# A change to a kernel

A Trainium2 kernel in Tile. Each change is traced through the code before it is run; then its result is given, and at the end why.

## The inputs

From the reference program:

~~~python
D_MODEL = 1024
BATCH = 1
SEQ = 1024
DEPTH = 1
GRID_W = 64
HEAD_DIM = 64
N_HEADS_DIL = 8
N_HEADS_NA = 8
WIDTH_DIL = N_HEADS_DIL * HEAD_DIM
WIDTH_NA = N_HEADS_NA * HEAD_DIM
DIL_PATTERNS = ((128, 1), (512, 4), (2048, 16))
QUERY_BLOCK = 64
NA_ROWS_MAX = 8
NA_COLS = 16
T5_BUCKETS = 32
T5_MAX_DISTANCE = 1024
D_FF = 2816
CONV_WIDTH = 3
RMS_EPS = 1e-6
IN_SPLITS = (WIDTH_DIL, WIDTH_DIL, WIDTH_DIL, WIDTH_NA, WIDTH_NA, WIDTH_NA, D_MODEL, D_MODEL)
IN_COLS = sum(IN_SPLITS)
kernel_name = "hybrid_dilated_neighbourhood_gated_encoder"
_drawn_inputs = setup_inputs
def setup_inputs(seed: int = 0) -> dict:
    key = jax.random.key(seed)
    ks = jax.random.split(key, 20)
    f32 = jnp.float32
    nrm = lambda k, shape, s: (jax.random.normal(k, shape, f32) * s)
    return {
        "x": nrm(ks[0], (BATCH, SEQ, D_MODEL), 1.0),
        "c": nrm(ks[1], (BATCH, D_MODEL), 1.0),
        "w_ada": nrm(ks[2], (DEPTH, D_MODEL, 6 * D_MODEL), D_MODEL ** -0.5),
        "b_ada": nrm(ks[3], (DEPTH, 6 * D_MODEL), 0.02),
        "g_mix": 1.0 + nrm(ks[4], (DEPTH, D_MODEL), 0.02),
        "w_in": nrm(ks[5], (DEPTH, D_MODEL, IN_COLS), D_MODEL ** -0.5),
        "rel_bias": nrm(ks[6], (T5_BUCKETS, N_HEADS_DIL), 0.5),
        "na_rpb": nrm(ks[7], (DEPTH, N_HEADS_NA, 2 * NA_ROWS_MAX - 1, 2 * NA_COLS - 1), 0.5),
        "w_branch_dil": nrm(ks[8], (DEPTH, WIDTH_DIL, D_MODEL), WIDTH_DIL ** -0.5),
        "w_branch_na": nrm(ks[9], (DEPTH, WIDTH_NA, D_MODEL), WIDTH_NA ** -0.5),
        "w_out": nrm(ks[10], (DEPTH, D_MODEL, D_MODEL), D_MODEL ** -0.5),
        "g_ffn": 1.0 + nrm(ks[11], (DEPTH, D_MODEL), 0.02),
        "w_up": nrm(ks[12], (DEPTH, D_MODEL, 2 * D_FF), D_MODEL ** -0.5),
        "conv_w": nrm(ks[13], (DEPTH, CONV_WIDTH, 2 * D_FF), CONV_WIDTH ** -0.5),
        "conv_b": nrm(ks[14], (DEPTH, 2 * D_FF), 0.01),
        "w_down": nrm(ks[15], (DEPTH, D_FF, D_MODEL), D_FF ** -0.5),
        "g_final": 1.0 + nrm(ks[16], (D_MODEL,), 0.02),
    }
def setup_inputs(seed=0):
    import zlib
    import numpy as np
    out = dict(_drawn_inputs(seed))
    spreads = {}
    factors = {'g_mix': 8.0, 'g_ffn': 4.053, 'conv_b': 21.502, 'g_final': 8.289}
    for name, (base, spread) in spreads.items():
        noise = np.random.default_rng([zlib.crc32(name.encode()), seed]).standard_normal(out[name].shape)
        drawn = base * np.exp(spread * noise) if base else spread * noise
        out[name] = __import__('jax').numpy.asarray(drawn.astype(out[name].dtype))
    for name, factor in factors.items():
        out[name] = (out[name] * factor).astype(out[name].dtype)
    return out
~~~

## The kernel

This version passes the check below. Parts that the changes do not touch are left out, as marked.

~~~python
import contextlib
import math
import itertools
import numpy as np
import concourse.bass as bass
from concourse import mybir
FT = mybir.dt.float32
FR = mybir.dt.float32r
AF = mybir.ActivationFunctionType
OP = mybir.AluOpType
PSUM = bass.MemoryType.PSUM
DRAM = bass.MemoryType.DRAM
S = 1024
D = 1024
KT = 8
FF = 22
EPS = 1e-6
NEG = -1e30
BIG = 3.0e38
G = 3
NA_T0 = (0, 2, 6, 10)
NA_NC = (6, 8, 8, 6)
def hybrid_encoder(tc, xT, c, w_ada, small, w_in, w_v, p1_bias, p23_bias, na_bias, ln2_mult, ident, w_br, w_out,
                   w_up, w_down, out):
    nc = tc.nc
    act, dve, pool, pe, sp = nc.scalar, nc.vector, nc.gpsimd, nc.tensor, nc.sync
    const = tc.alloc_tile_pool(name="const", bufs=1)
    wpool = tc.alloc_tile_pool(name="w", bufs=2)
    dram = tc.alloc_tile_pool(name="scr", bufs=1, space=DRAM)
    def f(ap):
        return ap.bitcast(FT)
    idt = const.tile([128, 128], FT, name="idt")
    sp.dma_start(idt, ident)
    sm = const.tile([128, 248], FT, name="sm")
    cs = const.tile([128, KT], FT, name="cs")
    sp.dma_start(cs, c)
    ones = const.tile([128, 1], FT, name="ones")
    dve.memset(ones, 1.0)
    ada = const.tile([128, 48], FT, name="ada")
    am1 = const.tile([128, KT], FT, name="am1")
    am2 = const.tile([128, KT], FT, name="am2")
    b_ada, g_mix, g_ffn, g_fin = sm[:, 0:48], sm[:, 48:56], sm[:, 56:64], sm[:, 64:72]
    conv = sm[:, 72:248].rearrange("p (j m) -> p j m", j=4)
    def split(raw, hi, lo, lo_eng):
        act.activation(hi, raw, AF.Copy)
        lo_eng.tensor_tensor(lo, raw, f(hi), OP.subtract)
    def w_load(src):
        raw = wpool.tile([128, KT, 128], FT, name="wraw")
        sp.dma_start(raw, src)
        return raw
    def w_split(raw, lo_eng):
        hi = wpool.tile([128, KT, 128], FR, name="whi")
        lo = wpool.tile([128, KT, 128], FR, name="wlo")
        split(raw, hi, lo, lo_eng)
        return hi, lo
    def weights(src, lo_eng):
        return w_split(w_load(src), lo_eng)
    def product(psum, w, moving, k0=0, n=KT, ks=None):
        whi, wlo = w
        for k in ks or range(n):
            mhi, mlo = moving(k)
            pe.matmul(psum, whi[:, k0 + k], mhi, start=k == 0, stop=False)
            pe.matmul(psum, whi[:, k0 + k], mlo, start=False, stop=False)
            pe.matmul(psum, wlo[:, k0 + k], mhi, start=False, stop=k == n - 1)
    halves = [slice(0, 512), slice(512, 1024)]
    hpool = tc.alloc_tile_pool(name="h", bufs=1, side="right")
    h = {}
    def add_sums(pcol, sq, first, last, n=4):
        for t in range(n):
            pe.matmul(pcol[:, t:t + 1], sq[:, t * 128:(t + 1) * 128], ones, start=first and t == 0,
                      stop=last and t == n - 1, skip_group_check=True)
    def rstd_of(pcol, n):
        r = wpool.tile([128, KT], FT, name="rs", bufs=2)
        dve.tensor_scalar(r[:, :n], pcol[:, :n], 1.0 / D, EPS, OP.mult, OP.add)
        act.activation(r[:, :n], r[:, :n], AF.Sqrt)
        dve.reciprocal(r[:, :n], r[:, :n])
        return r
    def bcast(r, psum_pool, tag, n=4):
        pb = psum_pool.tile([128, 512], FT, name="pbc", tag=tag)
        for t in range(n):
            pe.transpose(pb[:, t * 128:(t + 1) * 128], r[:, t:t + 1].to_broadcast([128, 128]), idt)
        return pb
    def h_tile(dtype=FR):
        return hpool.tile([128, 512], dtype, name="h", bufs=32)
    xpool = tc.alloc_tile_pool(name="xs", bufs=4, side="right", reuse_waits="tile")
    def x_tile():
        return xpool.tile([128, S], FT, name="x")
    va_s = dram.tile([S, 512], FT, name="vas")
    va_b = dram.tile([9, 128, 512], FT, name="vab")
    vb_c = dram.tile([S, 512], FT, name="vbc")
    vb_s = [dram.tile([64 * n, 512], FT, name=f"vb{cb}") for cb, n in enumerate(NA_NC)]
    g_scr = dram.tile([16, 128, S], FT, name="gs")
    o_scr = [dram.tile([4, 128, S], FT, name=n) for n in ("oa", "ob")]
    tpool = tc.alloc_tile_pool(name="tv", bufs=1, reuse_waits="tile")
    early = tc.alloc_tile_pool(name="early", bufs=1, reuse_waits="tile")
    ps = tc.alloc_tile_pool(name="ps0", bufs=1, space=PSUM, reuse_waits="tile")
    def t16(tag, dtype=FR):
        return tpool.tile([128, KT, 512], dtype, name=tag)
    def small_tile():
        return early.tile([128, 512], FT, name="mt", bufs=6)
    def stage():
        return ps.tile([128, 512], FT, name="st", bufs=2)
    def ada_sums(parts, pa=None, stop=True):
        first = pa is None
        pa = stage() if first else pa
        for i, (w, col) in enumerate(parts):
            for m in range(4):
                pe.matmul(pa[:, m:m + 1], w[:, m * 128:(m + 1) * 128], col, start=first and i + m == 0,
                          stop=stop and i == len(parts) - 1 and m == 3, skip_group_check=True)
        return pa
    def ada_rows(rows, ts, acc=None):
        for t in ts:
            if acc is None:
                acc = small_tile()
                dve.tensor_scalar(acc, rows[t], cs[:, t:t + 1], None, OP.mult)
            else:
                dve.scalar_tensor_tensor(acc, rows[t], cs[:, t:t + 1], acc, OP.mult, OP.add)
        return acc
    def ada_load(j, tag):
        if tag:
            tile = t16(tag, FT)
            tiles = [tile[:, t:t + 2] for t in range(0, KT, 2)]
        else:
            tiles = [x_tile().rearrange("p (a b) -> p a b", a=2) for _ in range(4)]
        for i, t in enumerate(tiles):
            sp.dma_start(t, w_ada[j][:, 2 * i:2 * i + 2])
        return [t[:, i] for t in tiles for i in range(2)]
    def ada_bias(c0, pa):
        cc = slice(c0, c0 + 4)
        dve.tensor_tensor(ada[:, cc], pa[:, :4], b_ada[:, cc], OP.add)
    def x_load(hf):
        x = []
        for kp in range(4):
            t = x_tile() if hf == 0 else wpool.tile([128, S], FT, name=("whi", "wlo")[kp % 2])
            sp.dma_start(t.rearrange("p (a b) -> p a b", a=2), xT[hf, kp])
            x += [t[:, 512 * i:512 * i + 512] for i in range(2)]
        return x
    def squares(x, engines):
        accs = []
        for k in range(KT):
            sq = small_tile()
            act.activation(sq, x[k], AF.Square)
            if k % 4:
                engines[k // 4].tensor_tensor(accs[-1], accs[-1], sq, OP.add)
            else:
                accs.append(sq)
        return accs
    def norm_sums(accs):
        pcol = ps.tile([128, 512], FT, name="pc")
        add_sums(pcol, accs[0], True, False)
        add_sums(pcol, accs[1], False, True)
        return pcol
    def modulate(x, hf, ks, pb):
        last = ()
        for k in [*ks, None]:
            if k is not None:
                hi, lo = h[hf, k] = h_tile(), h_tile()
                t, b = stage(), ada[:, k:k + 1]
                dve.scalar_tensor_tensor(t, x[k], am1[:, k:k + 1], pb, OP.mult, OP.mult)
                act.activation(hi, t, AF.Identity, bias=b)
            if last:
                dve.scalar_tensor_tensor(*last, OP.add, OP.subtract)
            last = k is not None and (lo, t, b, f(hi))
    def warm(n):
        for _ in range(n):
            pe.matmul(idle, idt, idt, start=True, stop=True)
    def piece_bias(q, pa):
        cc = [t[:, 0:16].rearrange("p (j q i) -> p j q i", j=2, q=4)[:, :, q] for t in (ada, b_ada)]
        dve.tensor_tensor(cc[0], pa[:, :4].rearrange("p (j i) -> p j i", j=2), cc[1], OP.add)
        ks = slice(2 * q, 2 * q + 2)
        dve.scalar_tensor_tensor(am1[:, ks], cc[0][:, 1], 1.0, g_mix[:, ks], OP.add, OP.mult)
    v_raws = itertools.count()
    def v_load(br, kp):
        raw = wpool.tile([128, 2, 512], FT, name="wraw") if next(v_raws) % 4 < 2 else \
            early.tile([128, 2, 512], FT, name="vraw", bufs=2)
        sp.dma_start(raw, w_v[br, kp])
        return raw
    def v_split(raw, w, kp):
        for i in range(2):
            split(raw[:, i], w[0][:, 2 * kp + i], w[1][:, 2 * kp + i], pool)
    def v_products(w, hf, k, banks, ts=range(4)):
        hi, lo = w
        for t in ts:
            p = banks[t]
            hhi, hlo = (x[:, t * 128:t * 128 + 128] for x in h[hf, k])
            pe.matmul(p, hhi, hi[:, k], start=k == 0, stop=False, skip_group_check=True)
            pe.matmul(p, hhi, lo[:, k], start=False, stop=False, skip_group_check=True)
            pe.matmul(p, hlo, hi[:, k], start=False, stop=k == KT - 1, skip_group_check=True)
    def v_banks():
        return [ps.tile([128, 512], FT, name="pj", bufs=5) for _ in range(4)]
    def v_out(br, hf, banks):
        for t, p in enumerate(banks):
            vs = small_tile()
            act.activation(vs, p, AF.Copy)
            sp.dma_start((va_s, vb_c)[br][hf * 512 + t * 128:hf * 512 + t * 128 + 128], vs)
    def va_chunks(cc):
        v4 = va_s.rearrange("(r t) n -> r t n", r=4)[:, :, cc]
        for r in range(4):
            sp.dma_start(va_b[1:8, 32 * r:32 * r + 32, cc], v4[r, 16:240].rearrange("(j p) n -> j p n", p=32))
        for j, t0 in ((0, 0), (8, 240)):
            sp.dma_start(va_b[j, 0:64, cc].rearrange("(r p) n -> r p n", r=4), v4[:, t0:t0 + 16])
    sig = early.tile([128, KT], FT, name="sig")
    act.activation(sig, cs, AF.Sigmoid)
    dve.tensor_tensor(cs, cs, sig, OP.mult)
    pas = {}
    with tc.manual_schedule(engines={e.engine for e in (sp, act, dve, pool, pe)}):
# ... lines 207 to 210 left out
        rows[1] = ada_load(1, "b1")
        raws.append(v_load(0, 1))
        rows[2] = ada_load(2, "b2")
        raws += [v_load(0, kp) for kp in (2, 3)]
        rows[3] = ada_load(3, "t0")
        x.append(x_load(1))
        vw = [(t16("a0"), t16("a1"))]
        idle = ps.tile([128, 512], FT, name="pj", bufs=5)[:, :128]
# ... lines 219 to 231 left out
        for q in range(4):
# ... lines 233 to 235 left out
            if q < 3:
                v_split(raws[q + 1], vw[0], q + 1)
                acc = ada_rows(rows[q + 1], range(6))
                pa = ada_sums([(rows[q + 1][t], cs[:, t:t + 1]) for t in (6, 7)], stop=False)
            else:
                accs = squares(x[1], (dve, dve))
# ... lines 242 to 245 left out
        raws = [v_load(1, kp) for kp in range(4)]
        vw.append((t16("b1"), t16("b2")))
        rows = {4: ada_load(4, "t0"), 5: ada_load(5, None)}
        pcol = norm_sums(accs)
# ... lines 250 to 255 left out
        for n in range(24):
            g, k = divmod(n, 8)
            br, hf = ((1, 0), (0, 1), (1, 1))[g]
            if k == 0:
                v_out(*old)
                banks = v_banks()
                old = br, hf, banks
            if n == 17:
                va_chunks(slice(0, 512))
            v_products(vw[br], hf, k, banks)
            if n == 0:
                pb = bcast(r, ps, "pc")
# ... lines 268 to 270 left out
            if n in (5, 6):
                qk_raw.append(w_load(w_in[4 * (n - 5)]))
            i = n // 2 - 2
            if n % 2 == 0 and 0 <= i < 8:
# ... lines 275 to 280 left out
            if n == 12:
                qk_w = [w_split(qk_raw[i], pool) for i in range(2)]
        v_out(*old)
    dve.scalar_tensor_tensor(am2, ada[:, 32:40], 1.0, g_ffn, OP.add, OP.mult)
    ps.release()
    early.release()
    tpool.release()
    xpool.release()
    qkpool = tc.alloc_tile_pool(name="qk", bufs=3, reuse_waits="tile")
    ps_g = tc.alloc_tile_pool(name="psg", bufs=2, space=PSUM, reuse_waits="tile")
    def qk_tiles(br, pr, ws=None):
        qt, kt = ((0, 4), (12, 16))[br]
        qs = [qkpool.tile([128, S], FR, name="qs") for _ in range(2)]
        ks = [qkpool.tile([128, S], FR, name="ks") for _ in range(2)]
        kl = [qkpool.tile([128, S], FR, name="kl") for _ in range(2)]
        qb = []
        def q_half(hf, w, p=None):
            cols = halves[hf]
            if p is None:
                p = ps_g.tile([128, 512], FT, name="pj")
                if br == 0:
                    product(p, w, lambda k: h[hf, k])
                else:
                    q_windows(p, w, hf)
            for i in range(2):
                a, b = slice(64 * i, 64 * i + 64), slice(64 - 64 * i, 128 - 64 * i)
                d, pp = qs[i][:, cols], p
                if br:
                    d = qs[i].rearrange("p (v r t) -> p v r t", v=64, r=4)[:, :, 2 * hf:2 * hf + 2]
                    pp = p.rearrange("p (r v t) -> p v r t", r=2, v=64)
                act.activation(d[a], pp[a], AF.Copy)
                dve.tensor_tensor(d[b], pp[a], f(d[a]), OP.subtract)
        def q_windows(p, w, hf):
            whi, wlo = w
            for k in range(KT):
                mhi, mlo = (t.rearrange("p (r w c t) -> p r c w t", r=2, w=16, c=4) for t in h[hf, k])
                for x, (ww, m) in enumerate(((whi, mhi), (whi, mlo), (wlo, mhi))):
                    for r in range(2):
                        pe.matmul(p[:, 256 * r:256 * r + 256], ww[:, k], m[:, r], start=k + x + r == 0,
                                  stop=k == KT - 1 and x == 2, skip_group_check=True)
        def q_blocks():
            for i in range(2):
                q = qkpool.tile([128, S], FR, name="qb", bufs=2)
                for r in range(4):
                    pool.tensor_scalar(q.rearrange("p (b r j) -> p r b j", b=8, r=4)[:, r],
                                       f(qs[i][:, 256 * r:256 * r + 256]).rearrange("p (b j) -> p b j", b=8), 1.0, None,
                                       OP.mult)
                qb.append(q)
        def k_half(hf, w, p=None):
            cols = halves[hf]
            if p is None:
                p = ps_g.tile([128, 512], FT, name="pj")
                product(p, w, lambda k: h[hf, k])
            for i in range(2):
                a, b = slice(64 * i, 64 * i + 64), slice(64 - 64 * i, 128 - 64 * i)
                kh, ll, pp = ks[i][:, cols], kl[i][:, cols], p
                if br:
                    kh, ll = (t.rearrange("p (w t r) -> p r w t", w=16, t=16)[:, 2 * hf:2 * hf + 2]
                              for t in (ks[i], kl[i]))
                    pp = p.rearrange("p (r w t) -> p r w t", r=2, w=16)
                for x in (a, b):
                    act.activation(kh[x], pp[a], AF.Copy, scale=0.125)
                for x in (a, b):
                    dve.scalar_tensor_tensor(ll[x], pp[a], 0.125, f(kh[a]), OP.mult, OP.subtract)
        if ws:
            for hf in range(2):
                q_half(hf, ws[0])
                k_half(hf, ws[1])
            q_blocks()
        else:
            w = weights(w_in[qt + pr], pool)
            for hf in range(2):
                q_half(hf, w)
            if br == 0:
                q_blocks()
            w = weights(w_in[kt + pr], pool)
            for hf in range(2):
                k_half(hf, w)
        return qs, ks, kl, qb
    def va_load(head, vr):
        cc = slice(64 * head, 64 * head + 64)
        sp.dma_start(vr[:, 0:8], va_s.rearrange("(t p) n -> p t n", p=128)[:, :, cc])
        sp.dma_start(vr[:, 8:15], va_b[1:8].rearrange("j p n -> p j n")[:, :, cc])
        for x_, j in ((0, 0), (64, 8)):
            sp.dma_start(vr[x_:x_ + 64, 15], va_b[j, 0:64, cc])
    def vb_load(head, vr):
        cc = slice(64 * head, 64 * head + 64)
        for cb in range(4):
            n = NA_NC[cb]
            sp.dma_start(vr[:16 * n, 4 * cb:4 * cb + 4], vb_s[cb].rearrange("(g p) n -> p g n", g=4)[:, :, cc])
    def v_tile(load, head, parts):
        vv = sm_pool.tile([128, 16, 128], FR, name="vv")
        lo = vv[:, :, 64:128]
        load(head, f(lo))
        for m, cs_ in parts:
            act.activation(vv[:m, cs_, 0:64], f(lo[:m, cs_]), AF.Copy)
            pool.tensor_tensor(lo[:m, cs_], f(lo[:m, cs_]), f(vv[:m, cs_, 0:64]), OP.subtract)
        return vv
    def vb_chunks(cc):
        for cb in range(4):
            t0, n = NA_T0[cb], NA_NC[cb]
            for r in range(4):
                sp.dma_start(vb_s[cb].rearrange("(w t r) n -> r w t n", r=4, t=n)[r, :, :, cc],
                             vb_c[256 * r:256 * r + 256, cc].rearrange("(w t) n -> w t n", t=16)[:, t0:t0 + n])
    qk = qk_tiles(0, 0, qk_w)
    ps_l = tc.alloc_tile_pool(name="psl", bufs=2, space=PSUM, reuse_waits="tile")
    ps_a = tc.alloc_tile_pool(name="psa", bufs=2, space=PSUM, reuse_waits="tile")
    sm_pool = tc.alloc_tile_pool(name="sm", bufs=2, reuse_waits="tile")
    def finish_o(po, dst):
        act.activation(dst, po[64:128], AF.Copy)
        dve.tensor_tensor(dst, po[0:64], dst, OP.add)
    def block_chunks(b):
        if b == 0:
            return (16, None), 256
        if b == 7:
            return (None, 208), 0
        return (32 * b - 16, 32 * b + 16), 128
    def attend_dil(pr, qk, work):
        qs, ks, kl, qb = qk
        u = [work.tile([128, S], FT, name=n) for n in ("u1", "u23")]
        st = sm_pool.tile([128, 2, 4, 8], FT, name="st")
        for i in range(2):
            head = 2 * pr + i
            a = slice(64 * i, 64 * i + 64)
            bt = sm_pool.tile([128, 896], FT, name="bias", bufs=2)
            sp.dma_start(bt[:, 0:512], p1_bias[head])
            sp.dma_start(bt[:, 512:896], p23_bias[head])
            pool.tensor_tensor(bt[:, 512:896], bt[:, 512:896], lnm, OP.add)
            vv = v_tile(va_load, head, ((128, slice(0, 16)),))
            def window(t, t0, n=1):
                if t0 is None:
                    return t.rearrange("p (r x t) -> p x r t", r=4, x=16)[:, 0:16:15]
                return t.rearrange("p (r t) -> p r t", r=4)[:, :, t0:t0 + 32 * n].rearrange("p r (c t) -> p c r t", c=n)
            def softmax(d, bias, pp, mi, li):
                dve.tensor_tensor_reduce(pp, d, bias, -1.0, BIG, OP.add, OP.min, mi)
                act.activation(pp, pp, AF.Exp, bias=mi, scale=-1.0, accum_out=li)
            def split_t(pt):
                th, tl = work.tile([128, 512], FR, name="th", bufs=3), work.tile([128, 512], FR, name="tl", bufs=3)
                act.activation(th, pt, AF.Copy)
                dve.tensor_tensor(tl, pt, f(th), OP.subtract)
                return th, tl
            for r in range(4):
                s = ps_l.tile([128, 512], FT, name="S")
                P = sm_pool.tile([128, 2, 256], FT, name="P", bufs=5)
                for g in range(2):
                    d = s[:, 256 * g:256 * g + 256]
                    qc = slice(256 * r + 128 * g, 256 * r + 128 * g + 128)
                    kc = slice(256 * r, 256 * r + 256)
                    pe.matmul(d, qs[i][:, qc], ks[i][:, kc], start=True, stop=False)
                    pe.matmul(d, qs[i][:, qc], kl[i][:, kc], start=False, stop=True)
                    e = 2 * r + g
                    softmax(d, bt[:, 640 - 128 * g:896 - 128 * g], P[:, g], st[:, i, 2, e:e + 1], st[:, i, 3, e:e + 1])
                pt = ps_a.tile([128, 512], FT, name="T")
                for kc in range(2):
                    for g in range(2):
                        pe.transpose(pt[:, 256 * kc + 128 * g:256 * kc + 128 * g + 128],
                                     P[:, g, 128 * kc:128 * kc + 128], idt)
                tt = split_t(pt)
                if r % 2 == 0:
                    po = ps_a.tile([128, 512], FT, name="O")
                for kc in range(2):
                    for x_, t in enumerate(tt):
                        pe.matmul(po[:, 256 * (r % 2):256 * (r % 2) + 256], vv[:, 2 * r + kc],
                                  t[:, 256 * kc:256 * kc + 256], start=kc == 0 and x_ == 0, stop=kc == 1 and x_ == 1)
                if r % 2:
                    dst = u[1][a, 256 * r - 256:256 * r + 256]
                    finish_o(po, dst)
            at = {}
            po = [None, None]
            for n, bs in enumerate(((0, 7), (1, 2), (3, 4), (5, 6))):
                s = ps_l.tile([128, 512], FT, name="S")
                P = sm_pool.tile([128, 2, 256], FT, name="P", bufs=5)
                for x_, b in enumerate(bs):
                    (t0, t1), off = block_chunks(b)
                    d = s[:, 256 * x_:256 * x_ + 256]
                    mid = t0 is not None and t1 is not None
                    for dd, *keys in [(d, t0, 2)] if mid else [(d[:, 0:128], t0), (d[:, 128:256], t1)]:
                        pe.matmul(dd, qb[i][:, 128 * b:128 * b + 128], window(ks[i], *keys), start=True, stop=False)
                        pe.matmul(dd, qb[i][:, 128 * b:128 * b + 128], window(kl[i], *keys), start=False, stop=True)
                    softmax(d, bt[:, off:off + 256], P[:, x_], st[:, i, 0, b:b + 1], st[:, i, 1, b:b + 1])
                    at[b] = P[:, x_]
                if n == 0:
                    continue
                grp = ((0, 8, 1), (2, 3), (4, 5), (6, 7))[n - 1] if n < 3 else (4, 5, 6, 7)
                for js in ([grp] if n < 3 else [(4, 5), (6, 7)]):
                    pt = ps_a.tile([128, 512], FT, name="T")
                    c0, where = 0, {}
                    for j in js:
                        where[j] = c0
                        for b in (j - 1, j):
                            if 0 <= b < 8:
                                o = 128 * (j - b if 0 < b < 7 else (b, j) in ((0, 0), (7, 7)))
                                pe.transpose(pt[:, c0:c0 + 128], at[b][:, o:o + 128], idt)
                                c0 += 128
                    tt = split_t(pt)
                    for j in js:
# ... lines 477 to 479 left out
                        for part in parts:
                            z = part[0] // 4
                            fresh = po[z] is None
                            if fresh:
                                po[z] = ps_a.tile([128, 512], FT, name="O")
                            c0 = where[j] + 128 * (part[0] - own_b[0])
                            w = 128 * len(part)
                            for x_, t in enumerate(tt):
                                pe.matmul(po[z][:, 128 * (part[0] % 4):128 * (part[0] % 4) + w], vv[:, ch],
                                          t[:, c0:c0 + w], start=fresh and x_ == 0, stop=False,
                                          skip_group_check=True)
            for z in range(2):
                dst = u[0][a, 512 * z:512 * z + 512]
                finish_o(po[z], dst)
        xs = work.tile([128, 2, 2, 8], FT, name="xs")
# ... lines 495 to 497 left out
        fa = work.tile([128, 2, 2, 8], FT, name="fa")
        fb = work.tile([128, 2, 2, 8], FT, name="fb")
        fl = work.tile([128, 2, 8], FT, name="fl")
        dve.tensor_tensor(fl, st[:, :, 0], xs[:, :, 0], OP.min)
        dve.tensor_tensor(fa[:, 0], fl, st[:, :, 0], OP.subtract)
        dve.tensor_tensor(fa[:, 1], fl, xs[:, :, 0], OP.subtract)
        act.activation(fa, fa, AF.Exp)
        dve.tensor_tensor(fb[:, 0], fa[:, 0], st[:, :, 1], OP.mult)
        dve.tensor_tensor(fb[:, 1], fa[:, 1], xs[:, :, 1], OP.mult)
        dve.tensor_tensor(fl, fb[:, 0], fb[:, 1], OP.add)
        dve.reciprocal(fl, fl)
        for g in range(2):
            dve.tensor_tensor(fa[:, g], fa[:, g], fl, OP.mult)
        fx = work.tile([128, 2, 8], FT, name="fx")
        for r in range(4):
            for q in range(4):
                dve.tensor_copy(fx[32 * q:32 * q + 32, :, 2 * r:2 * r + 2], fa[32 * r:32 * r + 32, 1, :, q:8:4])
        for g, fac in ((0, fa[:, 0]), (1, fx)):
            for z in range(2):
                fw = sm_pool.tile([128, 4, 2, 64], FT, name="P", bufs=5)
                act.activation(fw, fac[:, :, 4 * z:4 * z + 4].rearrange("p i b -> p b i")
                               .rearrange("p b (i o) -> p b i o", o=1).to_broadcast([128, 4, 2, 64]), AF.Copy)
                pt = ps_a.tile([128, 512], FT, name="T")
                for b in range(4):
                    pe.transpose(pt[:, 128 * b:128 * b + 128], fw[:, b], idt)
                dst = u[g][:, 512 * z:512 * z + 512]
                dve.tensor_tensor(dst, dst, pt, OP.mult)
        for z in range(2):
            dst = u[1].rearrange("p (r b j) -> p b r j", r=4, b=8)[:, 4 * z:4 * z + 4]
            src = u[0][:, 512 * z:512 * z + 512].rearrange("p (b r j) -> p b r j", b=4, r=4)
            pool.tensor_tensor(dst, dst, src, OP.add)
        sp.dma_start(o_scr[0][pr], u[1])
    def attend_na(pr, qk, work):
        qs, ks, kl, qb = qk
        oT = work.tile([128, S], FT, name="u1")
        for i in range(2):
            head = 2 * pr + i
            a = slice(64 * i, 64 * i + 64)
            kv, lv = (t.rearrange("p (w c) -> p w c", w=16) for t in (ks[i], kl[i]))
            st = work.tile([128, 2, 8], FT, name="stb")
            vv = v_tile(vb_load, head, ((96, slice(0, 4)), (128, slice(4, 12)), (96, slice(12, 16))))
            col = 0
            pn = {}
            for cb in range(4):
                t0, n = NA_T0[cb], NA_NC[cb]
                kn = 48 * n
                bt = sm_pool.tile([128, 896], FT, name="bias", bufs=2)
                sp.dma_start(bt[:, :2 * kn], na_bias[head][:, col:col + 2 * kn])
                P = sm_pool.tile([128, 2, 384], FT, name="P", bufs=5)
                for R in range(2):
                    s = ps_l.tile([128, 512], FT, name="S")
                    d = s[:, :kn]
                    qc = slice(256 * cb + 128 * R, 256 * cb + 128 * R + 128)
                    for x_, t in enumerate((kv, lv)):
                        pe.matmul(d, qs[i][:, qc], t[:, 4 * R:4 * R + 12, 4 * t0:4 * t0 + 4 * n], start=x_ == 0,
                                  stop=x_ == 1)
                    e = 2 * cb + R
                    pp = P[:, R, :kn]
                    dve.tensor_tensor_reduce(pp, d, bt[:, kn * R:kn * R + kn], -1.0, BIG, OP.add, OP.min,
                                             st[:, 0, e:e + 1])
                    act.activation(pp, pp, AF.Exp, bias=st[:, 0, e:e + 1], scale=-1.0, accum_out=st[:, 1, e:e + 1])
                col += 2 * kn
                dve.reciprocal(st[:, 1, 2 * cb:2 * cb + 2], st[:, 1, 2 * cb:2 * cb + 2])
                for R in range(2):
                    pp = P[:, R, :kn]
                    (pool, dve)[R].tensor_scalar(pp, pp, st[:, 1, 2 * cb + R:2 * cb + R + 1], None, OP.mult)
                pn[cb] = P
            for pair in ((0, 3), (1, 2)):
                m = 16 * NA_NC[pair[0]]
                t3 = []
                spots = [[(cb, 0, 0), (cb, 1, 0), (cb, 1, 1), (cb, 3, 1)] for cb in pair]
                spots.append([(pair[0], 2, 0), (pair[0], 2, 1), (pair[1], 2, 0), (pair[1], 2, 1)])
                for sp4 in spots:
                    pt = ps_a.tile([128, 512], FT, name="T")
                    for x_, (cb, g, R) in enumerate(sp4):
                        pe.transpose(pt[:m, 128 * x_:128 * x_ + 128], pn[cb][:, R, m * (g - R):m * (g - R) + m], idt)
                    th = work.tile([128, 512], FR, name="th", bufs=3)
                    tl = work.tile([128, 512], FR, name="tl", bufs=3)
                    act.activation(th[:m], pt[:m], AF.Copy)
                    dve.tensor_tensor(tl[:m], pt[:m], f(th[:m]), OP.subtract)
                    t3.append((th, tl))
                po = ps_a.tile([128, 512], FT, name="O")
                for y, cb in enumerate(pair):
                    jobs = ((1, t3[y], 128, 0, 256), (2, t3[2], 256 * y, 0, 256), (0, t3[y], 0, 0, 128),
                            (3, t3[y], 384, 128, 128))
                    for x_, (g, tt, c0, d0, n) in enumerate(jobs):
                        for t in tt:
                            pe.matmul(po[:, 256 * y + d0:256 * y + d0 + n], vv[:m, 4 * cb + g], t[:m, c0:c0 + n],
                                      start=x_ == 0 and t is tt[0], stop=x_ == 3 and t is tt[1],
                                      skip_group_check=True)
                for y, cb in enumerate(pair):
                    dst = oT[a].rearrange("p (r w t) -> p w r t", r=4, w=16)[:, :, :, 4 * cb:4 * cb + 4]
                    pv = po[:, 256 * y:256 * y + 256].rearrange("p (w r t) -> p w r t", w=16, r=4)
                    act.activation(dst, pv[64:128], AF.Copy)
                    dve.tensor_tensor(dst, pv[0:64], dst, OP.add)
        sp.dma_start(o_scr[1][pr], oT)
    def gate_tile(t):
        w = weights(w_in[24 + t], pool)
        for hf, cols in enumerate(halves):
            p = ps_g.tile([128, 512], FT, name="pj")
            product(p, w, lambda k: h[hf, k])
            g = gspool.tile([128, 512], FT, name="gs")
            act.activation(g, p, AF.Copy)
            sp.dma_start(g_scr[t][:, cols], g)
    gspool = tc.alloc_tile_pool(name="gs", bufs=2, side="right", reuse_waits="tile")
    with tc.tile_pool(name="at", bufs=2, reuse_waits="tile") as work:
        lnm = sm_pool.tile([128, 384], FT, name="lnm", bufs=1)
        sp.dma_start(lnm, ln2_mult)
        counts = (2, 2, 2, 2, 1, 1, 0, 6)
        for n in range(8):
            (attend_dil, attend_na)[n // 4](n % 4, qk, work)
            if n == 0:
                for hv in range(2):
                    vb_chunks(slice(hv * 256, hv * 256 + 256))
            if n < 7:
                qk = qk_tiles((n + 1) // 4, (n + 1) % 4)
                for t in range(sum(counts[:n]), sum(counts[:n + 1])):
                    gate_tile(t)
# ... lines 616 to 619 left out
    ps_l.release()
    qkpool.release()
    ps_g.release()
    gspool.release()
    hpool.release()
    ps = tc.alloc_tile_pool(name="ps", bufs=1, space=PSUM, reuse_waits="tile")
    mxpool = tc.alloc_tile_pool(name="mx", bufs=1, side="right", reuse_waits="tile")
    def half_tile(dtype=FT):
        return mxpool.tile([128, 512], dtype, name="x2", bufs=16)
    def load_x(src, hf, m):
        x = half_tile()
        sp.dma_start(x, src[m][:, halves[hf]])
        return x
    x2 = [[], []]
    mpool = tc.alloc_tile_pool(name="mg", bufs=1, side="right", reuse_waits="tile")
    ms = [mpool.tile([128, KT, S], FR, name=n) for n in ("mhi", "mlo")]
    def o_operands(br, tp):
        o = [tp.tile([128, 4, S], FR, name=f"o{br}{n}") for n in ("hi", "lo")]
        for hf in range(2):
            for pr in range(4):
                raw = opool.tile([128, 512], FT, name="oraw", bufs=4)
                sp.dma_start(raw, o_scr[br][pr][:, halves[hf]])
                split(raw, o[0][:, pr, halves[hf]], o[1][:, pr, halves[hf]], dve)
        return o
    opool = tc.alloc_tile_pool(name="o", bufs=1, reuse_waits="tile")
    o = [o_operands(0, opool)]
    sp_order = contextlib.ExitStack()
    with tc.tile_pool(name="gate", bufs=1, reuse_waits="tile") as work:
        sp_order.enter_context(tc.manual_schedule(engines={sp.engine}))
        w_raw = {m: w_load(w_br[m]) for m in range(2)}
        o.append(o_operands(1, work))
        for m in range(KT):
            w = w_split(w_raw[m], pool)
            if m + 2 < KT:
                w_raw[m + 2] = w_load(w_br[m + 2])
            for hf in range(2):
                sg = []
                for br in range(2):
                    g = work.tile([128, 512], FT, name="g", bufs=4)
                    sp.dma_start(g, g_scr[8 * br + m][:, halves[hf]])
                    act.activation(g, g, AF.Sigmoid)
                    p = ps.tile([128, 512], FT, name="pj", bufs=6)
                    product(p, w, lambda k: [t[:, k, halves[hf]] for t in o[br]], 4 * br, 4)
                    dve.tensor_tensor(g, p, g, OP.mult)
                    sg.append(g)
                dve.tensor_tensor(sg[0], sg[0], sg[1], OP.add)
                split(sg[0], ms[0][:, m, halves[hf]], ms[1][:, m, halves[hf]], dve)
                x2[hf].append(half_tile())
                sp.dma_start(x2[hf][-1], xT[hf, m // 2][:, m % 2])
        sp_order.close()
    opool.release()
    def operand(t, hi, lo, lo_eng):
        act.activation(hi, t, AF.Copy)
        lo_eng.tensor_tensor(lo, t, f(hi), OP.subtract)
    STEPS = (("11", "B11"), ("S2", "T2"), ("S1", "T1"), ("S3", "T3"), ("12", "B21"), ("S4", "B22"), ("22", "T4"))
    names = tuple(b for _, b in STEPS)
    def a_operands(raw, n, work, st, lo_eng=pool, last=False):
        a11, a12, a21, a22 = raw[0][:, 0], raw[0][:, 1], raw[1][:, 0], raw[1][:, 1]
        ws = big([128, 2, n, 128])
        S2, S1 = ws[:, 0], ws[:, 1]
        def pair(src, names, hi, lo, eng=pool):
            split(src, hi, lo, eng)
            for i, name in enumerate(names):
                st[name] = (hi[:, i], lo[:, i])
        pool.tensor_tensor(S1, a21, a22, OP.add)
        pool.tensor_tensor(S2, S1, a11, OP.subtract)
        pool.tensor_tensor(a21, a11, a21, OP.subtract)
        hi, lo = (wpool.tile([128, KT, 128], FR, name=t).rearrange("p (a b) m -> p a b m", a=2)[:, :, :n]
                  for t in ("whi", "wlo"))
        pair(raw[0], ("11", "12"), hi, lo, lo_eng)
        yield
        hi, lo = (work(t).tile([128, 2, n, 128], FR, name=t, bufs=3) for t in ("wsh", "wsl"))
        pair(ws, ("S2", "S1"), hi, lo)
        dve.tensor_tensor(a12, a12, S2, OP.subtract)
        yield
        hi, lo = (work(t).tile([128, 2, n, 128], FR, name=t, bufs=3) for t in ("wsh", "wsl"))
        pair(raw[1], ("S3", "22"), hi, lo)
        yield
        s4 = work("wsl").tile([128, 2, n, 128], FR, name="wsl", bufs=3) if last else big([128, 2, n, 128], FR)
        pair(raw[0][:, 1:2], ("S4",), s4[:, 0:1], s4[:, 1:2])
        yield
    def products(st, n, moving, done, seq=range(7), in_psum=False):
        p, c = {}, {}
        def bank(x_):
            p[x_] = ps.tile([128, 512], FT, name="pj", bufs=6)
            return p[x_]
        def tmp(x_):
            c[x_] = wide()
            return c[x_]
        for j in seq:
# ... lines 710 to 713 left out
            for k in range(n):
                bhi, blo = moving(b, k)
                pe.matmul(psum, whi[:, k], bhi, start=j < 4 and k == 0, stop=False, skip_group_check=True)
                pe.matmul(psum, whi[:, k], blo, start=False, stop=False, skip_group_check=True)
                pe.matmul(psum, wlo[:, k], bhi, start=False, stop=k == n - 1, skip_group_check=True)
                if k == 1:
                    yield -1
            if j == 0:
                act.activation(tmp("t"), psum, AF.Copy)
            elif j == 1:
                dve.tensor_tensor(c["t"], psum, c["t"], OP.add)
# ... lines 725 to 740 left out
    def reserve(tile_pool, tags):
        for name, size, bufs in tags:
            tile_pool.tile([128, size // 4], FT, name=name, bufs=bufs)
    keep = tc.alloc_tile_pool(name="keep", bufs=1, reuse_waits="tile")
    reserve(keep, (("wc", 2048, 5), ("big", 4096, 9)))
    def wide(dtype=FT):
        return keep.tile([128, 512], dtype, name="wc", bufs=5)
    def big(shape, dtype=FT):
        return keep.tile(shape, dtype, name="big", bufs=9)
# ... lines 750 to 752 left out
    def moved(n, src, then=None):
        hi, lo = ((work2 if n in ("B11", "T2", "T1", "T3") else work1[n]).tile(
            [128, 512], FR, name=n + e, bufs=G) for e in "hl")
        copy = ps.tile([128, 512], FT, name="stage", tag=next(stages))
        act.activation(copy, src, AF.Copy)
        act.activation(hi, src, AF.Copy)
        dve.tensor_tensor(lo, copy, f(hi), OP.subtract)
        if then:
            then(copy)
        return hi, lo
    def a_load(i):
        ra = big([128, S])
        sp.dma_start(ra, a_scr[i])
        return ra
# ... lines 767 to 780 left out
                def then(copy):
                    if n == "T2":
                        dve.tensor_tensor(b11, copy, b11, OP.subtract)
                    if n == "B21":
                        dve.tensor_tensor(b21, copy, t2, OP.subtract)
                mov[n].append(moved(n, t1[k] if n == "T1" else b[k][src], then))
            yield
    def end_operands(ends):
        ra = [a_load(i) for i in rest]
        yield
        yield
        spots = [(hf, i) for hf in range(2) for i in range(4)]
        for j in range(7):
            for x_, (hf, i) in enumerate(spots):
                if x_ // G == j:
                    ends[hf, i] = moved(names[j], ra[i][:, halves[hf]])
            yield
    def acc(m, hf, src):
        xx = x3[m, hf]
        dve.scalar_tensor_tensor(xx, src, ada[:, 40 + m:41 + m], xx, OP.mult, OP.add)
    jobs = [(g0, q) for g0 in range(0, 9, G) for q in range(4)]
    def down_load(g0, q):
        raw = []
        for i in range(2):
            r = wpool.tile([128, KT, 128], FT, name="wraw").rearrange("p (a b) m -> p a b m", a=2)[:, :, :G]
            sp.dma_start(r, w_down[q + 4 * i].rearrange("p (a b) m -> p a b m", a=2)[:, :, g0:g0 + G])
            raw.append(r)
        return raw
    oppools = [tc.alloc_tile_pool(name=n, bufs=1, reuse_waits="tile") for n in ("B11", "B21")]
    ops = {n: [p.tile([128, 4, 512], FR, name=n + e) for e in ("hi", "lo")] for n, p in zip(("B11", "B21"), oppools)}
    x_scr = dram.tile([KT, 128, S], FT, name="xs")
    a_scr = dram.tile([FF, 128, S], FT, name="as")
# ... lines 813 to 815 left out
    def shifted(src, b, hi, lo):
        act.activation(hi, src, AF.Identity, bias=b)
        dve.scalar_tensor_tensor(lo, src, b, f(hi), OP.add, OP.subtract)
    def out_tile(hf, m, sqa, scaled):
# ... lines 820 to 823 left out
        p = ps.tile([128, 512], FT, name="pj", bufs=6)
# ... lines 825 to 833 left out
        act.activation(scaled, xx, AF.Copy, scale=am2[:, m:m + 1])
# ... lines 835 to 837 left out
    def up_load(t):
        raw = []
        for i in range(2):
            r = big([128, KT, 128]) if t in (0,) or t > 1 and t % 2 else wpool.tile([128, KT, 128], FT, name="wraw")
            sp.dma_start(r, w_up[t + FF * i])
            raw.append(r.rearrange("p (a b) m -> p a b m", a=2))
        return raw
# ... lines 845 to 850 left out
    pcol = ps.tile([128, 512], FT, name="pcol")
# ... lines 852 to 874 left out
    oppool2 = tc.alloc_tile_pool(name="ops2", bufs=1, side="right", reuse_waits="tile")
    for n in ("T2", "T1", "T3"):
        ops[n] = [oppool2.tile([128, 4, 512], FR, name=n + e) for e in ("hi", "lo")]
    late = {n: [] for n in ("B22", "T4")}
    with tc.tile_pool(name="up", bufs=2, reuse_waits="tile") as work:
        def conv_in(y, t, hf, src):
            act.activation(y[:, halves[hf]], src, AF.Identity, bias=conv[:, 3, t:t + 1], scale=conv[:, 1, t:t + 1])
        def conv_taps(y, t, ph):
            w0, w2 = conv[:, 0, t:t + 1], conv[:, 2, t:t + 1]
            def tap(dst, src, wt):
                dve.scalar_tensor_tensor(y[:, dst], src, wt, y[:, dst], OP.mult, OP.add)
            tap(slice(256, 768), ph[0], w0)
            tap(slice(768, 1024), ph[1][:, 0:256], w0)
            tap(slice(1, 256), ph[1][:, 256:511], w0)
            tap(slice(0, 256), ph[0][:, 256:512], w2)
            tap(slice(256, 768), ph[1], w2)
            tap(slice(768, 1023), ph[0][:, 1:256], w2)
        def up_products(t, st, seq=range(7)):
            u, ys = [{}, {}], {i: big([128, S]) for i in range(2) if t == FF - 1}
            def done(i, hf, src):
                u[i][hf] = src
                if len(u[i]) == 1 and t < 2:
                    return
                with tc.high_priority(offset=-300 if t == FF - 1 else 0):
                    finish(i, hf)
            def finish(i, hf):
                if i not in ys:
                    ys[i] = big([128, S])
                for n in range(2) if t < 2 else (hf,):
                    conv_in(ys[i], t + FF * i, n, u[i][n])
                if len(u[i]) == 2:
                    conv_taps(ys[i], t + FF * i, u[i])
                if len(u[0]) + len(u[1]) == 4:
                    act.activation(ys[1], ys[1], AF.Gelu_apprx_tanh)
                    dve.tensor_tensor(ys[0], ys[0], ys[1], OP.mult)
                    sp.dma_start(a_scr[t], ys[0])
# ... lines 911 to 920 left out
        def advance(g):
            for j in g:
                if j >= 0:
                    return j
        pcol = ps.tile([128, 512], FT, name="pcol")
# ... lines 926 to 935 left out
        def t_split(n, k, src, b):
            shifted(src, b, ops[n][0][:, k], ops[n][1][:, k])
# ... lines 938 to 961 left out
        for t in range(FF):
# ... lines 963 to 970 left out
            for j in gens[t] if t < 2 else up_products(t, sts[t]):
# ... lines 972 to 978 left out
                if t == FF - 1 and j == 3:
                    oppool2.release()
                    work2 = tc.alloc_tile_pool(name="down2", bufs=1, side="right", reuse_waits="tile")
# ... lines 982 to 988 left out
    def x3_load(q):
        for m, hf in ((q + 4, 1), (q, 0), (q, 1), (q + 4, 0)):
            x3[m, hf] = load_x(x_scr, hf, m)
    work1 = {n: tc.alloc_tile_pool(name=n, bufs=1, reuse_waits="tile") for n in ("wsh", "wsl", "B21", "B22", "T4")}
# ... lines 993 to 1003 left out
        with tc.high_priority(offset=500):
# ... lines 1005 to 1022 left out
    def end_weights(m):
        raw = wpool.tile([128, KT, 128], FT, name="wraw")
        sp.dma_start(raw[:, :4].rearrange("p (a b) m -> p a b m", a=2),
                     w_down[m].rearrange("p (a b) m -> p a b m", a=2)[:, :, 9:11])
        w = big([128, 2, 4, 128], FR)
        split(raw[:, :4], w[:, 0], w[:, 1], dve)
        return w[:, 0], w[:, 1]
    def end_norm(hf, cs, bc, m):
        xx = x3[m, hf][:, cs]
        dve.scalar_tensor_tensor(xx, xx, g_fin[:, m:m + 1], bc, OP.mult, OP.mult)
        sp.dma_start(out[m][:, halves[hf]][:, cs], xx)
    end_w = {m: end_weights(m) for m in range(2)}
    before = None
    with tc.manual_schedule(engines={dve.engine}):
        for hf, cs in ((0, slice(0, 512)), (1, slice(0, 256)), (1, slice(256, 512))):
            n = cs.stop - cs.start
            late = []
            for m in range(KT):
                if hf == 0 and m + 2 < KT:
                    end_w[m + 2] = end_weights(m + 2)
                p = ps.tile([128, 512], FT, name="pj", bufs=6)[:, :n]
# ... lines 1044 to 1059 left out
            pcol = ps.tile([128, 512], FT, name="pcol")
# ... lines 1061 to 1077 left out
_POS = np.array([4 * t + r for r in range(4) for t in range(256)])
def _bucket(rel):
    n, exact = 16, 8
    a = np.abs(rel)
    af = np.maximum(a, 1).astype(np.float32)
    large = exact + (np.log(af / np.float32(exact)) / np.float32(math.log(1024 / exact))
                     * np.float32(n - exact)).astype(np.int32)
    large = np.minimum(large, n - 1)
    return np.where(rel > 0, n, 0) + np.where(a < exact, a, large)
def _p1_index():
    p = np.arange(128)[:, None]
    def window(u0, u1):
        r, u = np.divmod(np.arange(4 * (u1 - u0)), u1 - u0)
        rel = 4 * (u0 + u - 16 - p % 32) + r - p // 32
        return np.where(np.abs(rel) <= 64, _bucket(rel), 32)
    none = np.full((128, 64), 32)
    return np.concatenate([none, window(32, 48), window(0, 32), window(32, 64), window(16, 32), none], axis=1)
def _p23_index():
    p, u = np.arange(128)[:, None], np.arange(384)[None, :]
    dt = u - 128 - p
    near, far = np.abs(dt) <= 64, dt % 4 == 0
    return np.where(near | far, _bucket(4 * dt), 32), np.where(near & far, math.log(2.0), 0.0).astype(np.float32)
# ... lines 1100 to 1113 left out
def _rows(w):
    k, n = w.shape[0] // 128, w.shape[1] // 128
    return w.reshape(k, 128, n, 128).transpose(2, 1, 0, 3)
def _cols(v):
    return v.reshape(-1, 128).T
# ... lines 1119 to 1145 left out
def kernel(**inputs):
# ... lines 1147 to 1152 left out
    args = {k: nc.dram_tensor(k, v.shape, mybir.dt.from_np(v.dtype), kind="ExternalInput").ap()
            for k, v in arrays.items()}
    out = nc.dram_tensor("out", (KT, 128, S), FT, kind="ExternalOutput").ap()
# ... lines 1156 to 1163 left out
~~~

## The check

Each version is built for the chip and then run in the instruction-level simulator with its race detector on. The run must end, and the outputs must be finite and agree with the reference within bounds. A version can fail by a data race, a semaphore race, a deadlock, NaN or inf, wrong values, a read of memory that it has not written, or a refusal by the build. The simulator fills memory that was never written with NaN and refuses most reads of bytes that still belong to an earlier tile. Tile gives a tile its slot at its first write; tiles of one tag take their slots in the order in which the code first writes them, while other ready work may be reordered; a deadlock over slots is found when the kernel is built. The race detector takes semaphore waits and drains, with what follows from them, as order. Queue order serves between TensorE's matmuls and transposes, except in the row-tile case below; on another engine it does not order a compute instruction's write after an earlier compute instruction's read, whatever the distance. It also counts as data races, when nothing orders them, two engines on one PSUM bank and 32-partition quadrant, reads included; two matmuls from different row tiles of one tiling mode into one bank and quadrant; and two Pool instructions in which different Q7 cores both read or both write the same 16 partitions, the cores being counted from each operand's start partition. A wait on an engine's compute instruction covers its earlier compute instructions. Most reads of SBUF or PSUM bytes last written under another tensor's name are refused, padding included.

## Change 1, to the kernel above

~~~diff
--- before.py
+++ after.py
@@ -338,14 +338,18 @@
                     kh, ll = (t.rearrange("p (w t r) -> p r w t", w=16, t=16)[:, 2 * hf:2 * hf + 2]
                               for t in (ks[i], kl[i]))
                     pp = p.rearrange("p (r w t) -> p r w t", r=2, w=16)
-                for x in (a, b):
-                    act.activation(kh[x], pp[a], AF.Copy, scale=0.125)
-                for x in (a, b):
-                    dve.scalar_tensor_tensor(ll[x], pp[a], 0.125, f(kh[a]), OP.mult, OP.subtract)
+                act.activation(kh[a], pp[a], AF.Copy, scale=0.125)
+                dve.scalar_tensor_tensor(ll[a], pp[a], 0.125, f(kh[a]), OP.mult, OP.subtract)
+        def k_copies():
+            for i in range(2):
+                a, b = slice(64 * i, 64 * i + 64), slice(64 - 64 * i, 128 - 64 * i)
+                for t in (ks[i], kl[i]):
+                    sp.dma_start(f(t[b]), f(t[a]))
         if ws:
             for hf in range(2):
                 q_half(hf, ws[0])
                 k_half(hf, ws[1])
+            k_copies()
             q_blocks()
         else:
             w = weights(w_in[qt + pr], pool)
@@ -356,6 +360,7 @@
             w = weights(w_in[kt + pr], pool)
             for hf in range(2):
                 k_half(hf, w)
+            k_copies()
         return qs, ks, kl, qb
     def va_load(head, vr):
         cc = slice(64 * head, 64 * head + 64)
~~~

### Trace

1. The diff, hunk by hunk.
   - `k_half` loses both `for x in (a, b)` loops. ACT now writes only `kh[a]` and DVE only `ll[a]`. The PSUM tile is `p` (tag `pj`, pool `psg`).
   - A new `k_copies()` issues, for `i` in 0 and 1 and for `ks[i]` and `kl[i]`, one SP DMA `f(t[b]) <- f(t[a])` of [64, 1024] fp32.
   - `k_copies()` is called in the `ws` branch after both halves and before `q_blocks()`.
   - `k_copies()` is called in the other branch after both `k_half` calls.
   - No tag, pool or tile is added.

2. What did the removed writes hold? For i=0, a = 0:64 and b = 64:128; for i=1, a = 64:128 and b = 0:64. The old lines wrote `kh[b]` from `pp[a]` at scale 0.125, the same value as `kh[a]`. They wrote `ll[b]` as `pp[a] * 0.125 - f(kh[a])`, the same expression as `ll[a]`. So partitions b were an exact duplicate of partitions a in both tiles. A byte copy reproduces that duplicate.

3. Does the copy cover every column? With br=0, hf=0 writes columns 0:512 and hf=1 writes 512:1024 of partitions a. With br=1, the view `"p (w t r) -> p r w t"` with w=16, t=16, r=4 gives column 64w + 4t + r. The trip hf=0 fills r = 0 and 1, and hf=1 fills r = 2 and 3. After both trips all 1024 columns of a are written. `k_copies()` stands after both trips in each branch, so no unwritten byte is read. Its destination is all 1024 columns of b, so no column of b stays unwritten. The byte order is the same on both sides, so the permuted layout for br=1 is carried over unchanged.

4. Is the right half read for i=1? `k_copies` recomputes a = 64:128 and b = 0:64 for i=1, which matches `k_half`. The score matmuls `pe.matmul(d, qs[i][:, qc], ks[i][:, kc], ...)` contract all 128 partitions. `qs[i]` has the high part of q in a and the low part in b, each meeting the same k. The product is therefore the same as before. `attend_na` reads `kv` and `lv`, views of the same tiles, and `qb[i]` meets `window(ks[i], ...)` in the same way.

5. Is each DMA legal? It is SBUF to SBUF. Dim 0 steps one partition and starts at 0 or 64, and the row is a contiguous 4096 bytes. The Trainium skill, in DMA: Bandwidth & Descriptors, says a cast is only possible from GpSimd, and that a float32r destination always casts. Here `f` bitcasts both sides to float32, so there is no cast and SP may issue it. With 64 rows on both sides k is 16, so descriptors per engine are a handful, far below 65,535. Source and destination partitions are disjoint, so no element is named twice or overlapped.

6. Can the copy run before its source is complete? The source is written by four instructions per tile pair: ACT for `kh[a]` and DVE for `ll[a]`, in each of two halves. These write through `ks[i]` and `kl[i]`, and the DMA reads through a bitcast of the same tile. The dependency is recorded on the tile, so Tile places waits on ACT and on DVE. The DMA's own semaphore reaches its full count only after the data has landed. The PE reads of b wait on it in the same way, and so do the strided windows, which overlap the destination range.

7. Can the copy write over bytes that an older matmul still reads? `ks` and `kl` have 3 slots and each call takes 2. Pair 0 takes slots 0 and 1. In pair 1, `ks[0]` takes slot 2, and `ks[1]` needs the slot that pair 0's `ks[0]` leaves. The slot is given at the first write, which is `act.activation(kh[a], ...)` in hf=0, after the older tile is released by all its readers. The DMA into b depends on that write through its read of a, and it comes later. The older matmuls on all 128 partitions are therefore finished. With `reuse_waits="tile"` the question is whether the DMA, on a queue that did not take the slot itself, is ordered. It waits on the ACT write, which itself waited for the release, so the chain reaches the DMA. For `kl` the first writer is DVE, and the same chain holds.

8. Is the release of these tiles still right? The DMA reads `t[a]` and writes `t[b]`. As an accessor it counts toward the release, and the last matmul waits on it anyway. The last pair's tiles are used by `attend_na(3, ...)` before `qkpool.release()`.

9. Could the SP queue deadlock? `k_copies` for pair n+1 waits for `k_half`. Its i=1 part waits for a slot freed by the i=0 head of pair n. That head needs `bias` and `vv` loads on SP, which are traced earlier in `attend_dil(n)`. The copies take no slot, being second writes. The calls to `qk_tiles` stand outside the printed `manual_schedule` blocks, so SP instructions are placed when ready, in an order that respects dependencies. No cycle closes. The first call, with `qk_w`, needs only weights already split.

10. Neighbours on each engine. In `k_half`, DVE reads `p` and `f(kh[a])` after ACT read `p`, so the bank `pj` is shared by ACT and DVE. The DVE read of `kh[a]` forces it after the ACT instruction. The next i's ACT read of the same bank, in the other 64 partitions, lies in other quadrants, and Tile serializes same-bank pairs of two engines within one tile regardless. DVE has one PSUM input and one SBUF input, so the two-SBUF quadrant clause does not apply. No wait belonged only to a removed instruction, since each remaining access carries its own dependencies.

11. Is float32 data acceptable as a matmul operand of type float32r? The bytes copied were already written by ACT and DVE as float32r outputs, so the values are rounded and the copy is bit exact. The open point is whether the builder demands that the last writer of a float32r operand declare float32r. Among the printed lines every such operand has a float32r last writer. `v_tile`, for instance, DMAs into `f(lo)` and then rewrites `lo` on Pool. The Trainium skill does not say that such a demand exists, so this remains a risk and not a finding.

12. Weighing. Values, coverage, order, slots and the DMA dtype all close. The riskiest new access is the DMA write of `f(t[b])` that the score matmuls read as float32r. Its order closes through the tile's own dependencies, and its values close through the identical source in `t[a]`. The residual doubt is a build refusal over the float32 writer. The forecast is that the version passes.

Verdict before the run: it passes the check (chance of passing: 62 in 100).

### Result

The version passed the check. It also gave the right result on a Trainium2 chip.

## Why change 1 passed

A near version was refused by the build:

~~~text
ValueError: only gpsimd can initiate dmas that cast (dtypes that differ, or float32r to float32r), but attempted to cast in_=AP(tensor=Tile(name='ks_1132', shape=VecI64([128, 1024]), dtype=dt.float32r, base_partition=0, manual_sbuf_range=None, manual_base_name=None, donated_from=None), offset=0, ap=[[1024, 64], [1, 1024]], const_val=None, runtime_checks=(), dep_tracking_offset=None) to out=AP(tensor=Tile(name='ks_1132', shape=VecI64([128, 1024]), dtype=dt.float32r, base_partition=0, manual_sbuf_range=None, manual_base_name=None, donated_from=None), offset=65536, ap=[[1024, 64], [1, 1024]], const_val=None, runtime_checks=(), dep_tracking_offset=None)
[cut]
~~~

From that version to this one (the hunks that bear on the fault; 6 others are left out):

~~~diff
--- before.py
+++ after.py
@@ -336,5 +345,5 @@
                 a, b = slice(64 * i, 64 * i + 64), slice(64 - 64 * i, 128 - 64 * i)
                 for t in (ks[i], kl[i]):
-                    sp.dma_start(t[b], t[a])
+                    sp.dma_start(f(t[b]), f(t[a]))
         if ws:
             for hf in range(2):
~~~

The change replaces compute writes of the duplicate half with an SP copy between float32r tiles. It could most easily have broken on the dtype.

`sp.dma_start(f(t[b]), f(t[a]))` keeps it right. `f` bitcasts both sides to float32, so the DMA is a plain byte copy that SP may issue.

The near version wrote `sp.dma_start(t[b], t[a])` on tile `ks`. Its message refuses float32r to float32r on any engine but gpsimd. The printed access patterns fit i=0 exactly: 64 partitions of 1024 elements, from offset 0 to offset 65536 = 64 · 1024. The rule stands in the message, and the Trainium skill agrees that a float32r destination always casts.

The values hold because the removed writes to `kh[b]` and `ll[b]` used the same expression on `pp[a]` as those to `a`. `k_copies()` comes after both `k_half` trips, so all 1024 columns of `t[a]` are written. The order comes from Tile's tracking of the same tile through the bitcast, and the passing race check agrees.

The bytes copied are already outputs of ACT and DVE written as float32r, so the matmuls read the same values as before. Six other hunks between the two versions are left out; the message names only the cast in this DMA.

The trace in hindsight. The forecast was right. Step 5 decided it: it named the cast rule and the `f` bitcasts that avoid it, and steps 2, 3 and 6 closed values, coverage and order. One side remark in step 9 is false: the first call "needs only weights already split". `k_half` and `q_half` also read `h[hf, k]` in `product(p, w, lambda k: h[hf, k])`. Those tiles come from earlier work, so the finding stands. The counts recompute: four source writes per tile pair, k = 16 for 64 rows, 3 slots with 2 taken per call. Step 11's doubt, that the build might demand a float32r last writer, is settled by the result only for these SBUF to SBUF DMAs: this version builds and passes with float32 copies into `ks` and `kl`. No step rested on left-out lines.

To carry over. When a compute write of a float32r tile is replaced by an SP DMA, check that both operands are bitcast to float32, and that the source bytes were already written as float32r and completely before the copy.
